# A change to a kernel

A Trainium2 kernel in raw Bass for eight cores. Each change is traced through the code before it is run; then its result is given, and at the end why.

## The inputs

From the reference program:

~~~python
D_MODEL = 1024
BATCH = 8
SEQ = 2048
DEPTH = 1
DEC_BATCH = 128
DEC_SEQ = 4
HG_HEADS = 4
HG_DK = 128
HG_DV = 128
HG_WIDTH = HG_HEADS * HG_DK
GDN_HEADS = 4
GDN_DK = 128
GDN_DV = 128
GDN_QK = GDN_HEADS * GDN_DK
GDN_V = GDN_HEADS * GDN_DV
CONV_W = 4
CONV_CH = 2 * GDN_QK + GDN_V
MEM_LEN = 256
MEM_HEADS = 4
MEM_HD = 128
MEM_WIDTH = MEM_HEADS * MEM_HD
N_BRANCH = 3
FF_RAW = -(-8 * D_MODEL // 3)
FFN_HIDDEN = -(-FF_RAW // 256) * 256
IN_WIDTH = 4 * HG_WIDTH + CONV_CH + GDN_V + 2 * GDN_HEADS + MEM_WIDTH + N_BRANCH * D_MODEL
CHUNK = 64
EPS = 1e-6
F32 = jnp.float32
def setup_inputs(seed: int = 0) -> dict:
    key = jax.random.key(seed)
    ks = iter(jax.random.split(key, 32))
    def nrm(shape, scale):
        return jax.random.normal(next(ks), shape, F32) * scale
    def gain(shape):
        return 1.0 + nrm(shape, 0.05)
    a_log = jnp.log(jax.random.uniform(next(ks), (DEPTH, GDN_HEADS), F32, 1.0, 16.0))
    dtv = jnp.exp(jax.random.uniform(next(ks), (DEPTH, GDN_HEADS), F32,
                                     math.log(1e-3), math.log(1e-1)))
    dt_bias = dtv + jnp.log(-jnp.expm1(-dtv))
    return {
        "x_prompt": nrm((BATCH, SEQ, D_MODEL), 1.0),
        "x_sample": nrm((DEC_BATCH, DEC_SEQ, D_MODEL), 1.0),
        "mem_prompt": nrm((BATCH, MEM_LEN, D_MODEL), 1.0),
        "cache_mem_k": nrm((DEPTH, DEC_BATCH, MEM_LEN, MEM_HEADS, MEM_HD), 1.0),
        "cache_mem_v": nrm((DEPTH, DEC_BATCH, MEM_LEN, MEM_HEADS, MEM_HD), 1.0),
        "state_hgrn": nrm((DEPTH, DEC_BATCH, HG_HEADS, HG_DK, HG_DV), 0.5),
        "state_gdn": nrm((DEPTH, DEC_BATCH, GDN_HEADS, GDN_DK, GDN_DV), 0.1),
        "state_gdn_conv": nrm((DEPTH, DEC_BATCH, CONV_W - 1, CONV_CH), 1.0),
        "hg_lb_logits": nrm((DEPTH + 1, HG_WIDTH), 0.5),
        "g_pre_mix": gain((DEPTH, D_MODEL)),
        "w_in": nrm((DEPTH, D_MODEL, IN_WIDTH), D_MODEL ** -0.5),
        "w_conv": nrm((DEPTH, CONV_W, CONV_CH), 0.5),
        "a_log": a_log,
        "dt_bias": dt_bias,
        "g_hg_out": gain((DEPTH, HG_WIDTH)),
        "g_gdn_out": gain((DEPTH, GDN_DV)),
        "g_mem": gain((DEPTH, D_MODEL)),
        "w_mem_kv": nrm((DEPTH, D_MODEL, 2 * MEM_WIDTH), D_MODEL ** -0.5),
        "w_br_hg": nrm((DEPTH, HG_WIDTH, D_MODEL), HG_WIDTH ** -0.5),
        "w_br_gdn": nrm((DEPTH, GDN_V, D_MODEL), GDN_V ** -0.5),
        "w_br_mem": nrm((DEPTH, MEM_WIDTH, D_MODEL), MEM_WIDTH ** -0.5),
        "w_out": nrm((DEPTH, D_MODEL, D_MODEL), D_MODEL ** -0.5),
        "g_post_mix": gain((DEPTH, D_MODEL)),
        "g_pre_ffn": gain((DEPTH, D_MODEL)),
        "w_ffn_in": nrm((DEPTH, D_MODEL, 2 * FFN_HIDDEN), D_MODEL ** -0.5),
        "w_ffn_out": nrm((DEPTH, FFN_HIDDEN, D_MODEL), FFN_HIDDEN ** -0.5),
        "g_post_ffn": gain((DEPTH, D_MODEL)),
    }
~~~

## The kernel

This version passes the check below. Parts that the changes do not touch are left out, as marked.

~~~python
import numpy as np
import ml_dtypes
import concourse.bass as bass
import concourse.mybir as mybir
from concourse.ap import AP
from concourse.bass_utils import run_bass_kernel_spmd
F32 = mybir.dt.float32
BF16 = mybir.dt.bfloat16
AF = mybir.ActivationFunctionType
ALU = mybir.AluOpType
NCORES = 8
D = 1024
SEQ = 2048
NS = 16
TS = 4
NTOK = SEQ + NS * TS
MEM = 256
FFH = 2816
INW = 7688
EPS = 1e-6
# ... lines 21 to 29 left out
    def up(self, *key):
        self.n += self.step
        if self.filled:
            assert self.count[key] == self.n, (self.sem, key)
        else:
            assert key not in self.count, (self.sem, key)
            self.count[key] = self.n
        return self.sem, self.step
    def at(self, key):
        return self.count[key] if self.filled else 0
# ... lines 40 to 42 left out
    def then_inc(self, sem, step):
        return self
# ... lines 45 to 52 left out
    def wait_ge(self, sig, *key):
        if sig is None:
            return
        value = sig.at(key)
        if self.h is None or value <= self.seen.get(id(sig), 0):
            return
        self.flush()
        self.last = (sig.sem, value)
        self.seen[id(sig)] = value
# ... lines 62 to 70 left out
    def dma(self, out, in_):
        if self.h is None:
            return COUNTING
        self.flush()
        return self.h.dma_start(out=out, in_=in_)
    def mm(self, out, lhsT, rhs, start=True, stop=True):
        if self.h is None:
            return COUNTING
        return self.go(self.h.matmul(out, lhsT=lhsT, rhs=rhs, start=start, stop=stop))
    def tr(self, out, in_, ident):
        if self.h is None:
            return COUNTING
        return self.go(self.h.transpose(out=out, in_=in_, identity=ident))
    def act(self, out, in_, func, **kw):
        if self.h is None:
            return COUNTING
        return self.go(self.h.activation(out=out, in_=in_, func=func, **kw))
    def tt(self, out, in0, in1, op):
        if self.h is None:
            return COUNTING
        return self.go(self.h.tensor_tensor(out=out, in0=in0, in1=in1, op=op))
    def ts(self, out, in0, s1, s2, op0, op1=None):
        if self.h is None:
            return COUNTING
        if op1 is None:
            return self.go(self.h.tensor_scalar(out=out, in0=in0, scalar1=s1, scalar2=None, op0=op0))
        return self.go(self.h.tensor_scalar(out=out, in0=in0, scalar1=s1, scalar2=s2, op0=op0, op1=op1))
    def stt(self, out, in0, scalar, in1, op0, op1):
        if self.h is None:
            return COUNTING
        return self.go(self.h.scalar_tensor_tensor(out=out, in0=in0, scalar=scalar, in1=in1, op0=op0, op1=op1))
    def copy(self, out, in_):
        if self.h is None:
            return COUNTING
        return self.go(self.h.tensor_copy(out=out, in_=in_))
    def memset(self, out, val):
        if self.h is None:
            return COUNTING
        return self.go(self.h.memset(out, val))
# ... lines 110 to 122 left out
    before = e.turn.get(bank, (None,))
# ... lines 124 to 128 left out
        self.off = SB_BASE
        self.n = 0
    def at(self, name, shape, dtype, off):
        per = 2 if dtype == BF16 else 4
        for x in shape[1:]:
            per *= x
        assert off % 32 == 0 and off >= SB_BASE and off + per <= SB_TOP, (name, off, per)
        self.n += 1
        self.off = (off + per + 31) // 32 * 32
        return self.nc.alloc_sbuf_tensor_at("%s_%d" % (name, self.n), list(shape), dtype, offset=off)
    def new(self, name, shape, dtype):
        return self.at(name, shape, dtype, self.off)
# ... lines 141 to 153 left out
def bc_free(t_ap, n):
    ap = [list(x) for x in t_ap.ap]
    if len(ap) >= 2 and ap[-1][1] == 1:
        ap = ap[:-1]
    return AP(t_ap.tensor, t_ap.offset, ap + [[0, n]])
# ... lines 159 to 168 left out
    tt = np.arange(256)[None, :]
# ... lines 170 to 190 left out
def make_level_masks():
    t = np.arange(128)[:, None]
    u = np.arange(128)[None, :]
    ms = []
# ... lines 195 to 198 left out
    return np.concatenate(ms, axis=1).astype(ml_dtypes.bfloat16)
LMASK_ARR = make_level_masks()
TIMES = {
    "period": 28.0,
    "A": (0.0, 2.0, 6.0, 8.0, 10.0, 12.0, 14.0, 17.5, 21.0, 24.5),
    "B": (1.0, 4.0, 10.2, 10.5, 12.5, 14.5),
    "M": (0.0, 2.5, 5.0, 6.4, 8.9, 11.4),
    "M_at": 4.5,
# ... lines 207 to 214 stand in the diff
    "q_at": -3.0,
    "G": (0.0, 2.7),
# ... lines 217 to 246 left out
GTIMES = {
# ... lines 248 to 252 left out
    "P": (-14.3, -12.4, -10.3, -1.1),
    "B": (-97.5, -81.9),
    "N": (-6.4, -1.6, 3.1, 6.5, 8.5),
    "N_at": -114.0,
# ... lines 257 to 262 stand in the diff
    "pe": {},
    "act": {'L': {4: 0.3, 5: 0.4, 0: 1.6, 14: 1.9, 10: 2.2, 1: 2.0}, 'A': {11: 3.1, 6: 2.1, 9: 1.4, 12: 1.5, 1: 0.1}, 'P': {1: 6.1, 3: 1.1, 2: 1.8}, 'G': {2: 1.8, 1: 1.1}, 'R': {5: 0.6, 0: 0.5, 4: 2.9, 7: 2.8}, 'B': {0: 1.0}},
    "dve": {'P': {2: 3.1, 3: 0.1, 1: 1.3, 0: 0.6}, 'A': {1: 0.6, 2: 2.6}, 'L': {11: 2.7, 8: 1.5, 0: 0.3, 14: 0.9}, 'R': {5: 0.8, 2: 1.0, 3: 2.7, 4: 0.2}, 'G': {2: 0.2}},
    "pool": {'B': {0: 2.6, 1: 0.5}, 'A': {9: 2.1, 2: 1.0, 11: 1.1}, 'P': {1: 2.2, 3: 2.8}, 'R': {5: 2.6, 3: 3.3, 4: 1.0, 0: 3.1}, 'L': {2: 0.3, 13: 0.9, 12: 1.4}, 'G': {2: 1.4, 1: 3.6}},
}
def build_program():
    nc = bass.Bass("TRN2", target_bir_lowering=False)
    A = Place(nc)
    def din(name, shape, dt=F32):
        return nc.dram_tensor(name, list(shape), dt, kind="ExternalInput").ap()
    def dout(name, shape, dt=F32):
        return nc.dram_tensor(name, list(shape), dt, kind="ExternalOutput").ap()
    x_prompt = din("x_prompt", [SEQ, D])
    x_sample = din("x_sample", [NS * TS, D])
    mem_prompt = din("mem_prompt", [MEM, D])
# ... lines 278 to 284 left out
    w_hg = din("w_in_hgrn", [128, 8, 2048])
    w_gd = din("w_in_gdn", [128, 4, 8, 512])
    w_ba = din("w_in_gdn_ba", [128, 8, 8])
    w_mq = din("w_in_mem", [128, 8, 512])
# ... lines 289 to 294 left out
    g_mem = din("g_mem", [D])
    w_mem_kv = din("w_mem_kv", [128, 8, 1024])
# ... lines 297 to 303 left out
    w_ffn_out = din("w_ffn_out", [FFH, D])
    g_post_ffn = din("g_post_ffn", [D])
    consts_d = din("consts", [128, NCONST])
# ... lines 307 to 312 stand in the diff
    o_mv = dout("new_mem_v", [MEM, 512])
# ... lines 314 to 321 left out
    PS = [psum[:, 512 * i:512 * i + 512] for i in range(8)]
    PSB = [psum_bf[:, 1024 * i:1024 * i + 1024] for i in range(8)]
    PP = [psum[:, 1024 * i:1024 * i + 1024] for i in range(4)]
    sigs = []
    def sig(name, step=1):
        s = Sig(nc, name, step)
        sigs.append(s)
        return s
    cst = A.new("cst", [128, NCONST], F32)
    lmk = A.new("lmk", [128, 8, 128], BF16)
    ident_bf = A.new("identbf", [128, 128], BF16)
# ... lines 333 to 335 left out
    def C(name, rows=128):
# ... lines 337 to 354 left out
    for name, _, n in VROWS:
# ... lines 356 to 360 left out
    def vc(name, k=0, n=1):
        c0 = VC[name] + k
        return vec[:, c0:c0 + n]
# ... lines 364 to 372 left out
        for name, src, n in VROWS:
# ... lines 374 to 404 left out
    OFF_XNT = A.off
    OFF_OHG = OFF_XNT + 33792
    OFF_OGDN = OFF_OHG + 16896
    OFF_OMEM = OFF_OGDN + 16896
    OFF_MRG = OFF_OMEM + 16896
    OFF_MRG_END = OFF_MRG + 33792
    xnT = A.at("xnT", [128, 8, NTOK], BF16, OFF_XNT)
# ... lines 412 to 422 left out
    wb_ld = [sig("weights_b_k%d" % k, 16) for k in range(8)]
    n_ld = [sig("norm_rows%d" % i, 16) for i in range(3)]
    n_pe = sig("norm_pe")
    n_act = sig("norm_act")
    n_dve = sig("norm_dve")
# ... lines 428 to 435 left out
        for ti in range(N.ntiles):
# ... lines 437 to 440 left out
    def act_norm(e, N):
        def chain(ti):
            rows = rows_of(ti)
            st = lambda c: N.stat[0:rows, c + ti:c + ti + 1]
            e.wait_ge(n_dve, N.tag, "stat0")
            e.wait_ge(n_ld[ti % 3], N.tag, ti)
            if ti >= 2:
                e.wait_ge(n_pe, N.tag, "tr", ti - 2)
            e.act(N.xs[ti % 2][0:rows, :], N.xb[ti % 3][0:rows, :], AF.Square, accum_out=st(0)).then_inc(*n_act.up(N.tag, "sq", ti))
            yield
            e.wait_ge(n_act, N.tag, "sq", ti)
            e.act(st(32), st(0), AF.Ln, scale=1.0 / D, bias=EPS).then_inc(*n_act.up(N.tag, "ln", ti))
            e.wait_ge(n_act, N.tag, "ln", ti)
            e.act(st(64), st(32), AF.Exp, scale=-0.5).then_inc(*n_act.up(N.tag, "rstd", ti))
            yield
        return chain
    def pe_norm(e, N, bank):
        def chain(ti):
            rows = rows_of(ti)
            yield
            yield
            yield
            ps = PSB[bank(n_dve, N.tag, "dst", ti)]
            e.wait_ge(k_dve, "ones")
            e.wait_ge(n_dve, N.tag, "xs", ti)
            for k in range(8):
                t = e.tr(ps[:, k * 128:k * 128 + rows], N.xs[ti % 2][0:rows, k * 128:(k + 1) * 128], ident_bf[0:rows, 0:rows])
            t.then_inc(*n_pe.up(N.tag, "tr", ti))
            yield
            yield
        return chain
    def dve_stat(e, N):
        e.memset(N.stat[:, :], 0.0).then_inc(*n_dve.up(N.tag, "stat0"))
    def dve_norm(e, N, bank_of):
        def chain(ti):
            rows = rows_of(ti)
            yield
            yield
            e.wait_ge(n_act, N.tag, "rstd", ti)
            e.ts(N.xs[ti % 2][0:rows, :], N.xb[ti % 3][0:rows, :], N.stat[0:rows, 64 + ti:65 + ti], None, ALU.mult).then_inc(*n_dve.up(N.tag, "xs", ti))
            yield
            yield
            e.wait_ge(k_dve, "vec")
            e.wait_ge(n_pe, N.tag, "tr", ti)
            ps = PSB[bank_of[N.tag, "dst", ti]]
            e.tt(N.dst[:, :, 128 * ti:128 * ti + rows], ps[:, 0:1024].rearrange("p (k t) -> p k t", k=8)[:, :, 0:rows], bc_free(vc(N.gname, 0, 8), rows), ALU.mult).then_inc(*n_dve.up(N.tag, "dst", ti))
            yield
        return chain
    WG = 256
    Z0 = OFF_OMEM + 16000
# ... lines 491 to 493 left out
    A.off = OFF_OGDN
# ... lines 495 to 497 left out
    wz = A.new("wz", [128, 8, 512], BF16)
    wba = A.new("wba", [128, 8, 8], BF16)
    assert A.off <= Z0
    A.off = Z0
    NX = Norm("x", x_rows, 17, "g_pre_mix", xnT, OFF_OHG)
    assert A.off <= OFF_OGDN
    A.off = Z0
# ... lines 505 to 514 left out
    NT = [[A.new("gNT%d_%d" % (i, c), [128, 4, 128], BF16) for c in range(2)] for i in range(2)]
# ... lines 516 to 518 left out
    A.off = Z1
# ... lines 520 to 525 left out
    A.off = Z2
# ... lines 527 to 535 left out
    zsgS = A.new("gzsgS", [128, 4, 64], F32)
    eGlS = A.new("geGlS", [128, 4, NS], F32)
    gghalf = A.new("gghalf", [128, 1], F32)
# ... lines 539 to 542 left out
    PTF = [PTF0, A.new("gPTF1", [128, 4, 128], BF16)]
# ... lines 544 to 547 left out
    zsg = A.new("gzsg", [128, 4, WG], F32)
# ... lines 549 to 552 left out
    etok = A.new("getok", [128, 2, 8], F32)
# ... lines 554 to 563 left out
    whg = A.at("whg", [128, 8, 2048], BF16, Z1)
    cvs = A.at("gcvs", [128, 12, 64], F32, off_lnv)
    g_pe = sig("gdn_pe")
    g_act = sig("gdn_act")
    g_dve = sig("gdn_dve")
# ... lines 569 to 574 stand in the diff
    g_cvo = [sig("gdn_conv_rows_stored%d" % i, 16) for i in range(2)]
    g_so = sig("gdn_prompt_state_stored", 16)
    GW = [(WG * j, WG, 128, (0, 1), False) for j in range(8)] + [(SEQ, 64, 64, (0,), True)]
# ... lines 578 to 581 left out
    gbk = {}
    def heads(ps, rows, TT):
# ... lines 584 to 601 stand in the diff
    def glate(engine, stream, s):
        return GLAGS[engine].get(stream, {}).get(s, 0.0)
    def gdn_all(e, engine, streams):
        live = {}
        for t, _, (stream, j, s) in sorted((t + glate(engine, x[0], x[2]), n, x) for t, n, x in GSTEPS):
            if stream in streams:
                e.now = t
                if s == 0:
                    live[stream, j] = streams[stream](j)
                next(live[stream, j], None)
        for g in live.values():
            assert next(g, "end") == "end"
    def gdn_bank_end(key):
        name, j, rest = key[0], key[1], key[2:]
# ... lines 616 to 621 stand in the diff
            at = ("dve", "L", 1 + 3 * (rest[0] - 1))
# ... lines 623 to 629 stand in the diff
            at = ("act", "A", rest[0])
        elif name == "cact":
            at = ("dve", "A", 3 + rest[0])
# ... lines 633 to 638 left out
        engine, stream, s = at
        return GAT[stream, j, s] + glate(engine, stream, s)
    def pe_gdn(e):
        rel = {b: (-1000.0, -1000.0) for b in range(8)}
        def bank(sg, *key):
            free = [b for b in range(8) if rel[b][0] <= e.now]
            b = min(free, key=lambda x: (rel[x][1], x))
            end = gdn_bank_end(key)
            rel[b] = (end, end + 3)
            gbk[key] = b
            e.wait_ge(*turn(e, b, sg, *key))
            return PS[b]
# ... lines 651 to 656 stand in the diff
            ps = bank(g_act, "aexp", j)
# ... lines 658 to 665 left out
        def st_g(j):
# ... lines 667 to 670 left out
            for c in cs:
                ts = slice(c * TT, (c + 1) * TT)
# ... lines 673 to 682 left out
        def st_a(j):
# ... lines 684 to 732 left out
            yield
# ... lines 734 to 739 stand in the diff
            for c in cs:
# ... lines 741 to 766 left out
        def st_l(j):
# ... lines 768 to 778 left out
            for k in range(1, K):
# ... lines 780 to 792 left out
                for c in cs:
# ... lines 794 to 802 left out
                    m.then_inc(*g_pe.up("P", j, k, c))
                    yield
        def st_r(j):
# ... lines 806 to 819 stand in the diff
                e.wait_ge(g_dve, "kbg", j, c)
# ... lines 821 to 824 left out
            if not is_s:
                for c in cs:
# ... lines 827 to 833 left out
                    for h in range(4):
                        e.mm(ps[0:TT, h * 128:(h + 1) * 128], PTF[c][0:TT, h, 0:TT], vbt[g][c][0:TT, h, :], start=True, stop=False)
# ... lines 836 to 845 stand in the diff
# ... lines 846 to 853 left out
# ... lines 854 to 861 stand in the diff
                e.wait_ge(g_act, "sq2", j, c)
                e.mm(ps[:, 0:4 * TT], ones_bf[:, :], gsq2[:, c, :, 0:TT]).then_inc(*g_pe.up("nm", j, c))
# ... lines 864 to 870 stand in the diff
            ps = PS[gbk["aexp", j]]
# ... lines 872 to 880 left out
        def st_g(j):
# ... lines 882 to 899 left out
        def st_a(j):
# ... lines 901 to 958 left out
# ... lines 959 to 964 stand in the diff
        def st_l(j):
            (tok0, W, TT, cs, is_s) = GW[j]
            K = 2 if is_s else 7
            yield
            for k in range(1, K):
                nxt = k % 2
                yield
                for c in cs:
# ... lines 973 to 976 left out
                    if k < K - 1:
                        dst = PTb[nxt][c]
                    else:
                        dst = PTF[c]
# ... lines 981 to 984 left out
        def st_r(j):
            (tok0, W, TT, cs, is_s) = GW[j]
            def zt(p):
                e.wait_ge(g_pe, "z", j, p)
                if j > 0:
                    e.wait_ge(g_pool, "og", j - 1, GW[j - 1][3][-1])
                e.act(zsg[:, 2 * p:2 * p + 2, 0:W], two(PS[gbk["zs", j, p]], W), AF.Tanh, scale=0.5).then_inc(*g_act.up("zt", j, p))
# ... lines 992 to 995 left out
            if not is_s:
                for c in cs:
# ... lines 998 to 1001 left out
                    if c == 0:
                        zt(0)
                    yield
                    if c == 0:
# ... lines 1006 to 1013 stand in the diff
                e.act(gsq2[:, c, :, 0:TT], PS[gbk["t1", j, c]][:, 0:4 * TT].rearrange("p (h t) -> p h t", h=4), AF.Square).then_inc(*g_act.up("sq2", j, c))
# ... lines 1015 to 1023 left out
        def st_c(_):
            e.wait_ge(k_dve, "vec")
            e.act(gnA[:, :], vec[0:4, VC["a_log"]:VC["a_log"] + 1], AF.Exp).then_inc(*g_act.up("nA"))
# ... lines 1027 to 1033 stand in the diff
            e.wait_ge(g_act, "aexp", j)
            e.ts(gab[:, :, 0:W], gab[:, :, 0:W], 1e38, None, ALU.min).then_inc(*g_dve.up("cap", j))
# ... lines 1036 to 1071 left out
        def st_a(j):
# ... lines 1073 to 1113 left out
            if j > 0:
# ... lines 1115 to 1120 stand in the diff
            for c in cs:
# ... lines 1122 to 1174 left out
        def st_r(j):
            (tok0, W, TT, cs, is_s) = GW[j]
            g = j % 2
            def zs(p):
                e.wait_ge(g_act, "zt", j, p)
                e.stt(zsg[:, 2 * p:2 * p + 2, 0:W], zsg[:, 2 * p:2 * p + 2, 0:W], 1.0, two(PS[gbk["zs", j, p]], W), ALU.add, ALU.mult).then_inc(*g_dve.up("zs", j, p))
            yield
            if not is_s:
                for c in cs:
# ... lines 1184 to 1189 left out
                    e.tt(gSbf[:, :, :], gtmp[:, :, :], sv, ALU.add).then_inc(*g_dve.up("Sb", j, c))
                    e.tt(gS32[:, :, :], gtmp[:, :, :], sv, ALU.add).then_inc(*g_dve.up("S", j, c))
                    if c == 0:
# ... lines 1193 to 1202 stand in the diff
                e.wait_ge(g_act, "r2", j, c)
                e.stt(gln2[:, c, :, 0:TT], PS[gbk["t1", j, c]][:, 0:4 * TT].rearrange("p (h t) -> p h t", h=4), gghalf[:, 0:1], gln2[:, c, :, 0:TT], ALU.mult, ALU.mult).then_inc(*g_dve.up("t1", j, c))
            yield
        def st_c(_):
# ... lines 1207 to 1215 left out
            e.ts(wcv[:, :, :].rearrange("p j k -> p (j k)"), vc("w_conv", 0, 48), 0.5, None, ALU.mult).then_inc(*g_dve.up("wcv"))
            e.wait_ge(g_dve, "wcv")
            e.tt(dgw[:, :, :], AP(ident_bf, 0, [[128, 128], [0, 48], [1, 128]]), AP(wcv, 0, [[48, 128], [1, 48], [0, 128]]), ALU.mult).then_inc(*g_dve.up("dgw"))
# ... lines 1219 to 1225 stand in the diff
            for i in range(4):
                e.dma(wqkv[:, g, 2 * i:2 * i + 2, :], w_gd[:, g, 2 * i:2 * i + 2, :]).then_inc(*wa_ld[g].up("gdn", i))
        pool_masks(e)
        def st_g(j):
# ... lines 1230 to 1234 left out
            for c in cs:
                e.wait_ge(g_dve, "D1a", j, c)
                e.tt(D1[c][0:TT, :, 0:TT], D1[c][0:TT, :, 0:TT], negb, ALU.add).then_inc(*g_pool.up("D1", j, c))
            if j == 0:
# ... lines 1239 to 1245 stand in the diff
            yield
# ... lines 1247 to 1252 left out
        def st_a(j):
            (tok0, W, TT, cs, is_s) = GW[j]
            def sq(qk):
# ... lines 1256 to 1313 left out
        def st_p(j):
            (tok0, W, TT, cs, is_s) = GW[j]
            N = NT[j % 2]
            for c in cs:
                idb = AP(ident_bf, 0, [[128, TT], [0, 4], [1, TT]])
                e.wait_ge(g_dve, "NT", j, c)
                e.tt(N[c][0:TT, :, 0:TT], N[c][0:TT, :, 0:TT], idb, ALU.add).then_inc(*g_pool.up("NTI", j, c))
            yield
        def st_l(j):
# ... lines 1323 to 1335 stand in the diff
        e.dma(o_gdn_p, gS32[:, :, :]).then_inc(*g_so.up("S"))
    WH = 256
    OFF_MERGE_TH = Z1 + 24576 + 18432
    SQ2 = 128.0 ** -0.5
    A.off = OFF_MRG
# ... lines 1341 to 1354 left out
    A.off = OFF_KEEP_END
# ... lines 1356 to 1361 left out
    wq = A.at("wmq", [128, 8, 512], BF16, OFF_MERGE_TH)
# ... lines 1363 to 1366 left out
    off_khtS = A.off
# ... lines 1368 to 1376 stand in the diff
    qTs = A.new("mqTs", [128, 4, 64], BF16)
# ... lines 1378 to 1384 left out
    A.off = OFF_CT
# ... lines 1386 to 1397 left out
    memnT = A.at("memnT", [128, 8, MEM], BF16, OFF_OGDN)
    mxb = [A.new("mxb%d" % i, [128, D], F32) for i in range(2)]
    kvo = A.at("mkvo", [128, 2, 2, 512], F32, A.off - 8192)
# ... lines 1401 to 1407 stand in the diff
    h_pool = sig("hgrn_pool")
    h_so = sig("hgrn_prompt_state_stored", 16)
    m_pe = sig("mem_pe")
    m_act = sig("mem_act")
    m_dve = sig("mem_dve")
    m_kvo = [sig("mem_%s_stored" % s, 16) for s in "kv"]
    m_ld = [sig("mem_rows_loaded%d" % i, 16) for i in range(2)]
    m_kv = sig("mem_kv_weights_loaded", 16)
    m_wq = sig("mem_q_weights_loaded", 16)
# ... lines 1417 to 1424 left out
    def mix_order():
        steps = []
        def put(t, *step):
            steps.append((t, len(steps), step))
        period = TIMES["period"]
        for stream, start in (("A8", TIMES["A8_at"]), ("K", TIMES["K_at"]), ("a", TIMES["a_at"]), ("q", TIMES["q_at"])):
# ... lines 1431 to 1440 left out
        for stream in "GHkv":
# ... lines 1442 to 1444 left out
        for stream in ("g", "ge", "h", "he", "m", "ve"):
# ... lines 1446 to 1451 left out
    mbk = {}
# ... lines 1453 to 1456 left out
    def run_mix(e, engine, table):
        order = sorted((t + late(engine, stream, s), n, (stream, i, s)) for t, n, (stream, i, s) in MIX)
        for t, _, (stream, i, s) in order:
            f = table.get(stream)
            if f is not None:
                e.now = t
                f(i, s)
    def hw(j):
        return (256 * j, 256, j % 2) if j < 8 else (SEQ, 64, 1)
    def gdn_done(e):
        e.wait_ge(g_pool, "og", 7, 1)
        e.wait_ge(g_act, "r2", 7, 1)
# ... lines 1469 to 1474 stand in the diff
        e.wait_ge(g_so, "S")
# ... lines 1476 to 1479 left out
    def pe_mix(e):
        rel = {b: (-100.0, -100.0) for b in RING}
        def bank(by, sg, *key):
            engine, stream, i, s = by
            end = AT[stream, i, s] + late(engine, stream, s)
            free = [b for b in RING if rel[b][0] <= e.now and (b != 6 or not (TIMES["k_at"] < end and e.now < TIMES["ve_at"]))]
            b = min(free, key=lambda x: (rel[x][1], x))
            rel[b] = (end, end + 3)
            mbk[key] = b
            e.wait_ge(*turn(e, b, sg, *key))
            return PS[b]
# ... lines 1491 to 1529 left out
        def hb(n, s):
# ... lines 1531 to 1565 left out
            elif s == 4:
                ps = bank(("act", "B", n, 4), h_act, "ln", n)
# ... lines 1568 to 1597 stand in the diff
                for h in range(4):
                    for k in range(8):
                        e.wait_ge(m_wq, 7)
# ... lines 1601 to 1745 left out
    def act_mix(e):
# ... lines 1747 to 1781 left out
        def hb(n, s):
# ... lines 1783 to 1797 left out
            elif s == 4:
# ... lines 1799 to 1801 left out
                e.act(hln[:, :], PS[mbk["ln", n]][:, :], AF.Ln, scale=1.0 / 128, bias=EPS).then_inc(*h_act.up("ln", n))
# ... lines 1803 to 1829 stand in the diff
                    e.wait_ge(m_pe, "s", ti - 1, 1)
                e.wait_ge(m_pe, "q", ti)
                e.act(mqT[:, :, :], PS[mbk["q", ti]][:, :].rearrange("p (h t) -> p h t", h=4), AF.Copy, scale=SQ2).then_inc(*m_act.up("q", ti))
# ... lines 1833 to 1847 left out
        def mq(_, s):
# ... lines 1849 to 1887 left out
    def dve_mix(e):
# ... lines 1889 to 1932 left out
        def hb(n, s):
# ... lines 1934 to 1948 left out
            elif s == 5:
# ... lines 1950 to 1953 left out
# ... lines 1954 to 1973 stand in the diff
                    e.wait_ge(m_pe, "s", ti, p)
                    e.nmax(mnmx[:, ti, 2 * p:2 * p + 2], two(PS[mbk["E", ti, p]], 256)).then_inc(*m_dve.up("mx", ti, p))
# ... lines 1976 to 1983 left out
        def gu(u, s):
# ... lines 1985 to 2030 left out
        def ms(_, s):
# ... lines 2032 to 2035 left out
            elif s == 1:
# ... lines 2037 to 2039 left out
                for h in range(4):
                    t = e.ts(sP[:, h, :], sPf[:, h, :], mrd[0:64, 0, h:h + 1], None, ALU.mult)
                t.then_inc(*s_dve.up("P"))
        def mve(_, s):
# ... lines 2044 to 2055 stand in the diff
            if s == 7:
# ... lines 2057 to 2116 left out
        def he(_, s):
# ... lines 2118 to 2121 left out
        def mk(u, s):
# ... lines 2123 to 2126 left out
        def mv(u, s):
# ... lines 2128 to 2139 stand in the diff
        e.wait_ge(s_pool, "DM0")
        run_mix(e, "pool", {"A": ha, "g": gi, "G": gu, "H": hu, "he": he, "k": mk, "v": mv})
        pool_merge_weights(e)
    def sp_mix(e):
        def load(v):
            if v > 1:
                e.wait_ge(s_st[v % 2], v - 2)
            e.dma(s0f[v % 2][:, :, :, :], st_gdn_in[v] if v < 8 else st_hg_in[v - 8]).then_inc(*s_f[v % 2].up(v))
        def store(v):
# ... lines 2149 to 2156 stand in the diff
        e.wait_ge(m_dve, "Vsb", 1)
        e.dma(o_mk.rearrange("(mt p) c -> p mt c", p=128), kvo[:, 0, :, :]).then_inc(*m_kvo[0].up("k"))
        e.dma(o_mv.rearrange("(mt p) c -> p mt c", p=128), kvo[:, 1, :, :]).then_inc(*m_kvo[1].up("v"))
# ... lines 2160 to 2166 left out
    A.off = OFF_MRG_END
# ... lines 2168 to 2211 left out
        for j, (fc, t0, W) in enumerate(MG):
# ... lines 2213 to 2219 left out
        for j, (fc, t0, W) in enumerate(MG):
# ... lines 2221 to 2246 left out
        for j, (fc, t0, W) in enumerate(MG):
# ... lines 2248 to 2264 left out
    A.off = OFF_HNT_END
# ... lines 2266 to 2270 left out
    A.off = OFF_HNT_END
# ... lines 2272 to 2274 left out
    A.off = OFF_WO + 16384
# ... lines 2276 to 2318 left out
        for _ in ffn:
# ... lines 2320 to 2371 left out
        for ti in range(17):
# ... lines 2373 to 2380 left out
        for ti in range(17):
# ... lines 2382 to 2385 left out
    A.off = OFF_H_END
# ... lines 2387 to 2391 left out
    A.off = SB_BASE
# ... lines 2393 to 2650 left out
    R = res.results
# ... lines 2652 to 2654 left out
    mk = np.stack([R[c]["new_mem_k"].reshape(MEM, 4, 128) for c in range(NCORES)], 0)[None]
# ... lines 2656 to 2663 left out
~~~

## The check

Each version is built for the chip and then run in the instruction-level simulator with its race detector on. The run must end, and the outputs must be finite and agree with the reference within bounds. A version can fail by a data race, a semaphore race, a deadlock, NaN or inf, wrong values, a read of memory that it has not written, or a refusal by the build. The simulator fills memory that was never written with NaN and refuses most reads of bytes that still belong to an earlier tile.

## Change 1, to the kernel above

~~~diff
--- before.py
+++ after.py
@@ -207,8 +207,8 @@
     "M_pitch": 14.6,
     "A8": (0.0, 1.2, 3.2, 5.2, 7.2, 9.2, 11.2, 13.2, 15.2, 18.2),
     "A8_at": -29.4,
-    "K": (-0.2, 3.4, 8.4, 12.4, 16.4),
-    "K_at": -27.0,
+    "K": (-14.0,),
+    "K_at": 0.0,
     "a": (-0.6, 5.5),
     "a_at": -5.4,
     "q": (-5.4,),
@@ -257,6 +257,8 @@
     "N_pitch": 5.4,
     "N2_at": -65.2,
     "N2_pitch": 9.1,
+    "ends": (0.0, 0.0, 0.0, 0.0, 0.0, 0.0, 0.0, 0.0, 0.0, 0.0, 0.0, 0.0, 0.0, 0.0, 0.0, 0.0, 0.0, 0.0, 0.0, 0.0, 0.0, 0.0, 0.0, 0.0),
+    "K": (495.0, 505.0, 545.0, 550.0),
     "C": (-113.2, -105.4, -76.1, -32.8),
 }
 GLAGS = {
@@ -307,6 +309,9 @@
     lmask_d = din("lmasks", [128, 1024], BF16)
     w_ffn_in_h = nc.dram_tensor("w_ffn_in_h", [22, 128, 8, 2, 128], BF16, kind="Internal").ap()
     w_ffn_out_h = nc.dram_tensor("w_ffn_out_h", [22, 128, D], BF16, kind="Internal").ap()
+    w_hg_h = nc.dram_tensor("w_hg_h", [8, 128, 2048], BF16, kind="Internal").ap()
+    w_kv_h = nc.dram_tensor("w_kv_h", [8, 128, 1024], BF16, kind="Internal").ap()
+    w_mq_h = nc.dram_tensor("w_mq_h", [8, 128, 512], BF16, kind="Internal").ap()
     y_prompt = dout("y_prompt", [SEQ, D])
     y_sample = dout("y_sample", [NS * TS, D])
     o_mk = dout("new_mem_k", [MEM, 512])
@@ -569,6 +574,7 @@
     g_pool = sig("gdn_pool")
     c_in = sig("ffn_in_cast", 16)
     c_out = sig("ffn_out_cast", 16)
+    c_mix = sig("second_stage_weights_cast", 16)
     g_wz = sig("gdn_z_weights_loaded", 16)
     g_ba = sig("gdn_gate_weights_loaded", 16)
     g_crow = sig("gdn_conv_rows_loaded", 16)
@@ -584,18 +590,23 @@
         return ps[0:rows, :].rearrange("p (h t) -> p h t", h=4)[:, :, 0:TT]
     def two(ps, W):
         return ps[:, :].rearrange("p (c t) -> p c t", c=2)[:, :, 0:W]
+    GENDS = (0, 1, 7, 8)
     def gdn_order():
         steps = []
         for stream in "LRGAPB":
             for j in range(len(GW)):
+                at = GTIMES["period"] * j
+                if j in GENDS:
+                    at += GTIMES["ends"][4 * "LRGAPB".index(stream) + GENDS.index(j)]
                 for s, t in enumerate(GTIMES[stream]):
-                    steps.append((GTIMES["period"] * j + t, len(steps), (stream, j, s)))
+                    steps.append((at + t, len(steps), (stream, j, s)))
         for ti in range(NX.ntiles):
             for s, t in enumerate(GTIMES["N"]):
                 at = GTIMES["N_at"] + GTIMES["N_pitch"] * ti if ti < 2 else GTIMES["N2_at"] + GTIMES["N2_pitch"] * (ti - 2)
                 steps.append((at + t, len(steps), ("N", ti, s)))
-        for s, t in enumerate(GTIMES["C"]):
-            steps.append((t, len(steps), ("C", 0, s)))
+        for stream in "CK":
+            for s, t in enumerate(GTIMES[stream]):
+                steps.append((t, len(steps), (stream, 0, s)))
         return steps
     GSTEPS = gdn_order()
     GAT = {step: t for t, _, step in GSTEPS}
@@ -616,6 +627,12 @@
         if name == "x":
             at = ("dve", "N", 4)
             j = rest[0]
+        elif name == "m":
+            at = ("dve", "K", 1)
+            j = 0
+        elif name == "kvo":
+            at = ("act", "K", 2 + j)
+            j = 0
         elif name in ("T", "P"):
             at = ("dve" if name == "T" and rest[1] == 1 else "act", "L", 2 + 3 * (rest[0] - 1) + rest[1])
         elif name == "V":
@@ -623,7 +640,7 @@
         elif name == "vn":
             at = ("act", "R", 1 + 2 * rest[0])
         elif name == "zs":
-            at = ("dve", "R", 1 + rest[0] if j < 8 else 1)
+            at = ("dve", "R", 1 + rest[0]) if j < 8 else ("dve", "A", 12)
         elif name == "S":
             at = ("dve", "R", 2 + 2 * rest[0])
         elif name == "cx":
@@ -651,6 +668,15 @@
         def norm_bank(sg, *key):
             bank(sg, *key)
             return gbk[key]
+        def zproj(j, p):
+            (tok0, W, TT, cs, is_s) = GW[j]
+            ps = bank(g_dve, "zs", j, p)
+            e.wait_ge(g_wz, 3)
+            for hh in range(2):
+                h = 2 * p + hh
+                for k in range(8):
+                    m = e.mm(ps[:, hh * 256:hh * 256 + W], wz[:, k, h * 128:(h + 1) * 128], xnT[:, k, tok0:tok0 + W], start=(k == 0), stop=(k == 7))
+            m.then_inc(*g_pe.up("z", j, p))
         def st_b(j):
             (tok0, W, TT, cs, is_s) = GW[j]
             e.wait_ge(n_dve, "x", "dst", min(2 * j + 1, 16))
@@ -734,6 +760,28 @@
             qs(1)
             yield
             yield
+            if is_s:
+                zproj(j, 0)
+                zproj(j, 1)
+            yield
+        def st_k(_):
+            yield
+            for ti in range(2):
+                bank(n_dve, "m", "dst", ti)
+                e.wait_ge(n_dve, "m", "xs", ti)
+                for k in range(8):
+                    m = e.tr(PSB[gbk["m", "dst", ti]][:, k * 128:(k + 1) * 128], mxs[ti][:, k * 128:(k + 1) * 128], ident_bf[:, :])
+                m.then_inc(*n_pe.up("m", "tr", ti))
+            yield
+            e.wait_ge(n_dve, "m", "dst", 1)
+            for mt in range(2):
+                for i in range(2):
+                    ps = bank(m_act, "kvo", mt, i)
+                    for k in range(8):
+                        e.wait_ge(m_kv, 7)
+                        m = e.mm(ps[:, :], memnT[:, k, mt * 128:(mt + 1) * 128], wkv[:, k, i * 512:(i + 1) * 512], start=(k == 0), stop=(k == 7))
+                    m.then_inc(*m_pe.up("kvo", mt, i))
+                yield
         def st_p(j):
             (tok0, W, TT, cs, is_s) = GW[j]
             e.wait_ge(g_dve, "kn", j)
@@ -806,14 +854,6 @@
             (tok0, W, TT, cs, is_s) = GW[j]
             K = 2 if is_s else 7
             g = j % 2
-            def zproj(p):
-                ps = bank(g_dve, "zs", j, p)
-                e.wait_ge(g_wz, 3)
-                for hh in range(2):
-                    h = 2 * p + hh
-                    for k in range(8):
-                        m = e.mm(ps[:, hh * 256:hh * 256 + W], wz[:, k, h * 128:(h + 1) * 128], xnT[:, k, tok0:tok0 + W], start=(k == 0), stop=(k == 7))
-                m.then_inc(*g_pe.up("z", j, p))
             for c in cs:
                 ps = bank(g_act, "nw", j, c)
                 e.wait_ge(g_act, "P", j, K - 1, c)
@@ -836,10 +876,10 @@
                         m = e.mm(ps[0:TT, h * 128:(h + 1) * 128], nwT[c][:, h, 0:TT], gSbf[:, h, :], start=False, stop=True)
                     m.then_inc(*g_pe.up("u", j, c))
                     if c == 0:
-                        zproj(0)
+                        zproj(j, 0)
                     yield
                     if c == 0:
-                        zproj(1)
+                        zproj(j, 1)
                     oT = bank(g_dve, "t1", j, c)
                     e.wait_ge(g_act, "vn", j, c)
                     e.wait_ge(g_dve, "Aqk", j, c)
@@ -854,8 +894,6 @@
                     m.then_inc(*g_pe.up("o", j, c))
                     yield
             else:
-                zproj(0)
-                zproj(1)
                 return
             for c in cs:
                 ps = bank(g_act, "ln2", j, c)
@@ -864,7 +902,7 @@
             yield
             yield
             yield
-        gdn_all(e, "pe", {"L": st_l, "R": st_r, "G": st_g, "A": st_a, "P": st_p, "B": st_b, "N": pe_norm(e, NX, norm_bank)})
+        gdn_all(e, "pe", {"L": st_l, "R": st_r, "G": st_g, "A": st_a, "P": st_p, "B": st_b, "N": pe_norm(e, NX, norm_bank), "K": st_k})
     def act_gdn(e):
         def st_b(j):
             (tok0, W, TT, cs, is_s) = GW[j]
@@ -959,6 +997,28 @@
             rq(1)
             yield
             yield
+            if is_s:
+                for p in range(2):
+                    e.wait_ge(g_pe, "z", j, p)
+                    e.act(zsgS[:, 2 * p:2 * p + 2, :], two(PS[gbk["zs", j, p]], W), AF.Tanh, scale=0.5).then_inc(*g_act.up("zt", j, p))
+            yield
+        def st_k(_):
+            e.wait_ge(n_dve, "m", "stat0")
+            for ti in range(2):
+                e.wait_ge(m_ld[ti], ti)
+                e.act(mxs[ti][:, :], mxb[ti][:, :], AF.Square, accum_out=mstat[:, 0, ti:ti + 1]).then_inc(*n_act.up("m", "sq", ti))
+            e.wait_ge(n_act, "m", "sq", 1)
+            e.act(mstat[:, 1, :], mstat[:, 0, :], AF.Ln, scale=1.0 / D, bias=EPS).then_inc(*n_act.up("m", "ln"))
+            e.wait_ge(n_act, "m", "ln")
+            e.act(mstat[:, 2, :], mstat[:, 1, :], AF.Exp, scale=-0.5).then_inc(*n_act.up("m", "rstd"))
+            yield
+            yield
+            for mt in range(2):
+                for i in range(2):
+                    e.wait_ge(n_dve, "m", "xs", 1)
+                    e.wait_ge(m_pe, "kvo", mt, i)
+                    e.act(kvo[:, i, mt, :], PS[gbk["kvo", mt, i]][:, :], AF.Copy).then_inc(*m_act.up("kvo", mt, i))
+                yield
         def st_p(j):
             for s in range(4):
                 yield
@@ -1006,8 +1066,6 @@
                         zt(1)
                     yield
             else:
-                zt(0)
-                zt(1)
                 return
             for c in cs:
                 e.wait_ge(g_pe, "o", j, c)
@@ -1027,7 +1085,7 @@
             yield
             act_consts(e)
             yield
-        gdn_all(e, "act", {"L": st_l, "R": st_r, "G": st_g, "A": st_a, "P": st_p, "B": st_b, "N": act_norm(e, NX), "C": st_c})
+        gdn_all(e, "act", {"L": st_l, "R": st_r, "G": st_g, "A": st_a, "P": st_p, "B": st_b, "N": act_norm(e, NX), "C": st_c, "K": st_k})
     def dve_gdn(e):
         def st_b(j):
             (tok0, W, TT, cs, is_s) = GW[j]
@@ -1115,6 +1173,32 @@
                 e.wait_ge(g_pe, "ktr", j - 1)
             e.tt(knT[:, :, 0:W], cact[:, 4:8, 0:W], glnv[:, :, 0:W], ALU.mult).then_inc(*g_dve.up("kn", j))
             yield
+            if is_s:
+                for p in range(2):
+                    e.wait_ge(g_act, "zt", j, p)
+                    z = zsgS[:, 2 * p:2 * p + 2, :]
+                    e.stt(z, z, 1.0, two(PS[gbk["zs", j, p]], W), ALU.add, ALU.mult).then_inc(*g_dve.up("zs", j, p))
+                e.wait_ge(g_dve, "zs", j, 1)
+                e.ts(zsgS[:, :, :], zsgS[:, :, :], gghalf[:, 0:1], None, ALU.mult).then_inc(*g_dve.up("zsg", j))
+            yield
+        def st_k(_):
+            e.wait_ge(g_pe, "c", 8, 5)
+            e.memset(mstat[:, :, :], 0.0).then_inc(*n_dve.up("m", "stat0"))
+            for ti in range(2):
+                e.wait_ge(n_act, "m", "rstd")
+                e.ts(mxs[ti][:, :], mxb[ti][:, :], mstat[:, 2, ti:ti + 1], None, ALU.mult).then_inc(*n_dve.up("m", "xs", ti))
+            yield
+            for ti in range(2):
+                e.wait_ge(n_pe, "m", "tr", ti)
+                ps = PSB[gbk["m", "dst", ti]][:, :].rearrange("p (k t) -> p k t", k=8)
+                e.tt(memnT[:, :, 128 * ti:128 * ti + 128], ps, bc_free(vc("g_mem", 0, 8), 128), ALU.mult).then_inc(*n_dve.up("m", "dst", ti))
+            yield
+            for mt in range(2):
+                e.wait_ge(g_pe, "Gbc", 8, 0)
+                e.wait_ge(g_act, "etok", 8)
+                e.wait_ge(m_act, "kvo", mt, 1)
+                e.copy(Vsb[:, mt, :], kvo[:, 1, mt, :]).then_inc(*m_dve.up("Vsb", mt))
+                yield
         def st_p(j):
             (tok0, W, TT, cs, is_s) = GW[j]
             g = j % 2
@@ -1193,10 +1277,6 @@
                         zs(1)
                     yield
             else:
-                zs(0)
-                zs(1)
-                e.wait_ge(g_dve, "zs", j, 1)
-                e.ts(zsgS[:, :, :], zsg[:, :, 0:W], gghalf[:, 0:1], None, ALU.mult).then_inc(*g_dve.up("zsg", j))
                 return
             yield
             for c in cs:
@@ -1219,7 +1299,7 @@
             yield
             dve_bounds(e)
             yield
-        gdn_all(e, "dve", {"L": st_l, "R": st_r, "G": st_g, "A": st_a, "P": st_p, "B": st_b, "N": dve_norm(e, NX, gbk), "C": st_c})
+        gdn_all(e, "dve", {"L": st_l, "R": st_r, "G": st_g, "A": st_a, "P": st_p, "B": st_b, "N": dve_norm(e, NX, gbk), "C": st_c, "K": st_k})
     def pool_gdn(e):
         e.dma(wba[:, :, :], w_ba).then_inc(*g_ba.up("ba"))
         for g in range(3):
@@ -1239,7 +1319,12 @@
                 for i in range(4):
                     e.dma(wz[:, 2 * i:2 * i + 2, :], w_gd[:, 3, 2 * i:2 * i + 2, :]).then_inc(*g_wz.up(i))
                 e.dma(crow[:, :, :, :], st_conv_in).then_inc(*g_crow.up("crow"))
-            for k in range(max(3 * j - 3, 0), min(3 * j, 22)):
+            if 1 <= j <= 4:
+                for k in (2 * j - 2, 2 * j - 1):
+                    e.dma(w_hg_h[k], w_hg[:, k, :]).then_inc(*c_mix.up("hg", k))
+                    e.dma(w_kv_h[k], w_mem_kv[:, k, :]).then_inc(*c_mix.up("kv", k))
+                    e.dma(w_mq_h[k], w_mq[:, k, :]).then_inc(*c_mix.up("mq", k))
+            for k in range(max(4 * j - 12, 0), min(4 * j - 8, 22)):
                 e.dma(w_ffn_in_h[k], w_ffn_in[k]).then_inc(*c_in.up(k))
                 e.dma(w_ffn_out_h[k], w_ffn_out[128 * k:128 * k + 128, :]).then_inc(*c_out.up(k))
             yield
@@ -1323,13 +1408,21 @@
             if GW[j][4]:
                 e.wait_ge(g_pe, "qs", 8, 1, 1)
                 e.wait_ge(g_dve, "kn", 8)
+                e.wait_ge(c_mix, "mq", 7)
                 for k in range(8):
-                    e.dma(whg[:, k, :], w_hg[:, k, :]).then_inc(*wb_ld[k].up("hgrn"))
+                    e.dma(whg[:, k, :], w_hg_h[k]).then_inc(*wb_ld[k].up("hgrn"))
+                e.wait_ge(g_pe, "z", 7, 1)
+                e.wait_ge(g_pe, "z", 8, 1)
+                for k in range(8):
+                    e.dma(wkv[:, k, :], w_kv_h[k]).then_inc(*m_kv.up(k))
             yield
         gdn_all(e, "pool", {"L": st_l, "R": st_r, "G": st_g, "A": st_a, "P": st_p})
     def sp_gdn(e):
         e.wait_ge(g_act, "cvo", 7, 5)
         e.dma(o_conv_p, cvp[:, :, :]).then_inc(*g_cvo[0].up(7))
+        e.wait_ge(g_pe, "c", 8, 5)
+        for ti in range(2):
+            e.dma(mxb[ti][:, :], mem_prompt[128 * ti:128 * ti + 128, :]).then_inc(*m_ld[ti].up(ti))
         e.wait_ge(g_act, "cvo", 8, 5)
         e.dma(o_conv_s, cvs[:, :, :]).then_inc(*g_cvo[1].up(8))
         e.wait_ge(g_dve, "S", 7, 1)
@@ -1368,9 +1461,9 @@
     khtS = A.new("hkhtS", [64, 4, 128], BF16)
     vS = A.new("hvS", [64, 512], BF16)
     thgS = A.new("hthgS", [128, 4, 64], F32)
+    mqT = A.new("mqT", [128, 4, 128], BF16)
     KT = A.new("mKT", [128, 4, MEM], BF16)
     Vsb = A.new("mVsb", [128, 2, 512], BF16)
-    mqT = A.new("mqT", [128, 4, 128], BF16)
     mP = A.new("mP", [128, 4, MEM], BF16)
     mPT = A.at("mPT", [128, 8, 128], BF16, A.off - 2048)
     mO = A.new("mO", [128, 512], BF16)
@@ -1401,7 +1494,8 @@
     mxs = [A.new("mxs%d" % i, [128, D], BF16) for i in range(2)]
     mstat = A.new("mstat", [128, 3, 2], F32)
     assert A.off <= OFF_OMEM
-    wkv = A.at("wkv", [128, 8, 1024], BF16, OFF_OMEM)
+    wkv = A.at("wkv", [128, 8, 1024], BF16, A.off)
+    assert A.off <= Z0
     h_pe = sig("hgrn_pe")
     h_act = sig("hgrn_act")
     h_dve = sig("hgrn_dve")
@@ -1469,6 +1563,8 @@
         e.wait_ge(g_pe, "nm", 7, 1)
         e.wait_ge(g_dve, "zsg", 8)
         e.wait_ge(g_act, "zt", 8, 1)
+        e.wait_ge(m_act, "kvo", 1, 1)
+        e.wait_ge(m_dve, "Vsb", 1)
         e.wait_ge(g_pe, "z", 8, 1)
         e.wait_ge(g_cvo[0], 7)
         e.wait_ge(g_cvo[1], 8)
@@ -1568,30 +1664,13 @@
                 e.wait_ge(h_act, "sq", n)
                 e.mm(ps[:, :], ones_bf[:, :], hsq[:, :]).then_inc(*h_pe.up("nm", n))
         def kv(_, s):
-            if s == 1:
-                for ti in range(2):
-                    bank(("dve", "K", 0, 1), n_dve, "m", "dst", ti)
-                    e.wait_ge(n_dve, "m", "xs", ti)
+            for p in range(2):
+                ps = bank(("act", "K", 0, 0), m_act, "KT", p)
+                for hh in range(2):
+                    h = 2 * p + hh
                     for k in range(8):
-                        m = e.tr(PSB[mbk["m", "dst", ti]][:, k * 128:(k + 1) * 128], mxs[ti][:, k * 128:(k + 1) * 128], ident_bf[:, :])
-                    m.then_inc(*n_pe.up("m", "tr", ti))
-            elif s == 2:
-                e.wait_ge(n_dve, "m", "dst", 1)
-                for p in range(2):
-                    ps = bank(("act", "K", 0, 2), m_act, "KT", p)
-                    for hh in range(2):
-                        h = 2 * p + hh
-                        for k in range(8):
-                            e.wait_ge(m_kv, 7)
-                            m = e.mm(ps[:, 256 * hh:256 * hh + 256], wkv[:, k, h * 128:(h + 1) * 128], memnT[:, k, :], start=(k == 0), stop=(k == 7))
-                    m.then_inc(*m_pe.up("KT", p))
-            elif s >= 3:
-                mt = s - 3
-                for i in range(2):
-                    ps = bank(("act", "K", 0, s), m_act, "kvo", mt, i)
-                    for k in range(8):
-                        m = e.mm(ps[:, :], memnT[:, k, mt * 128:(mt + 1) * 128], wkv[:, k, i * 512:(i + 1) * 512], start=(k == 0), stop=(k == 7))
-                    m.then_inc(*m_pe.up("kvo", mt, i))
+                        m = e.mm(ps[:, 256 * hh:256 * hh + 256], wkv[:, k, h * 128:(h + 1) * 128], memnT[:, k, :], start=(k == 0), stop=(k == 7))
+                m.then_inc(*m_pe.up("KT", p))
         def mp(ti, s):
             if s == 0:
                 ps = bank(("act", "M", ti, 0), m_act, "q", ti)
@@ -1803,27 +1882,9 @@
                 e.wait_ge(h_act, "ln", n)
                 e.act(hln[:, :], hln[:, :], AF.Exp, scale=-0.5).then_inc(*h_act.up("rstd", n))
         def kv(_, s):
-            if s == 0:
-                e.wait_ge(n_dve, "m", "stat0")
-                for ti in range(2):
-                    e.wait_ge(m_ld[ti], ti)
-                    if ti:
-                        e.wait_ge(n_act, "m", "sq", 0)
-                    e.act(mP[:, :, :].rearrange("p h m -> p (h m)"), mxb[ti][:, :], AF.Square, accum_out=mstat[:, 0, ti:ti + 1]).then_inc(*n_act.up("m", "sq", ti))
-                e.wait_ge(n_act, "m", "sq", 1)
-                e.act(mstat[:, 1, :], mstat[:, 0, :], AF.Ln, scale=1.0 / D, bias=EPS).then_inc(*n_act.up("m", "ln"))
-                e.wait_ge(n_act, "m", "ln")
-                e.act(mstat[:, 2, :], mstat[:, 1, :], AF.Exp, scale=-0.5).then_inc(*n_act.up("m", "rstd"))
-            elif s == 2:
-                for p in range(2):
-                    e.wait_ge(m_pe, "KT", p)
-                    e.act(KT[:, 2 * p:2 * p + 2, :], two(PS[mbk["KT", p]], 256), AF.Copy).then_inc(*m_act.up("KT", p))
-            elif s >= 3:
-                mt = s - 3
-                for i in range(2):
-                    e.wait_ge(n_dve, "m", "xs", 1)
-                    e.wait_ge(m_pe, "kvo", mt, i)
-                    e.act(kvo[:, i, mt, :], PS[mbk["kvo", mt, i]][:, :], AF.Copy).then_inc(*m_act.up("kvo", mt, i))
+            for p in range(2):
+                e.wait_ge(m_pe, "KT", p)
+                e.act(KT[:, 2 * p:2 * p + 2, :], two(PS[mbk["KT", p]], 256), AF.Copy).then_inc(*m_act.up("KT", p))
         def mp(ti, s):
             if s == 0:
                 if ti > 0:
@@ -1954,20 +2015,6 @@
                 e.wait_ge(m_kvo[0], "k")
                 e.wait_ge(m_kvo[1], "v")
                 e.tt(ohgT[:, :, 128 * n:128 * n + 128], hln[:, :].rearrange("p (h t) -> p h t", h=4), thg_2[g][:, :, 128 * ti:128 * ti + 128], ALU.mult).then_inc(*h_dve.up("o", n))
-        def kv(_, s):
-            if s == 0:
-                for ti in range(2):
-                    e.wait_ge(n_act, "m", "rstd")
-                    e.ts(mxs[ti][:, :], mxb[ti][:, :], mstat[:, 2, ti:ti + 1], None, ALU.mult).then_inc(*n_dve.up("m", "xs", ti))
-            elif s == 1:
-                for ti in range(2):
-                    e.wait_ge(n_pe, "m", "tr", ti)
-                    src = PSB[mbk["m", "dst", ti]][:, :].rearrange("p (k t) -> p k t", k=8)
-                    e.tt(memnT[:, :, 128 * ti:128 * ti + 128], src, bc_free(vc("g_mem", 0, 8), 128), ALU.mult).then_inc(*n_dve.up("m", "dst", ti))
-            elif s >= 3:
-                mt = s - 3
-                e.wait_ge(m_act, "kvo", mt, 1)
-                e.copy(Vsb[:, mt, :], kvo[:, 1, mt, :]).then_inc(*m_dve.up("Vsb", mt))
         def mp(ti, s):
             if s == 1:
                 for p in range(2):
@@ -2044,12 +2091,11 @@
             e.wait_ge(s_pe, "pv", 7)
             e.ts(omemT[:, :, SEQ:SEQ + 64], PS[6][:, 0:256].rearrange("p (h t) -> p h t", h=4), 0.5, None, ALU.mult).then_inc(*s_dve.up("oms"))
         gdn_done(e)
-        e.memset(mstat[:, :, :], 0.0).then_inc(*n_dve.up("m", "stat0"))
         e.memset(mden[:, :, :], 0.0)
         e.ts(hghalf[:, :], vc("g_hg", 0, 4), 0.25, None, ALU.mult).then_inc(*h_dve.up("ghalf"))
         e.memset(hS32[:, :, :], 0.0)
         e.memset(hSbf[:, :, :], 0.0).then_inc(*h_dve.up("S00"))
-        run_mix(e, "dve", {"A": ha, "a": hs, "B": hb, "K": kv, "M": mp, "G": gu, "ge": ge, "H": hu, "he": he, "k": mk, "m": ms, "ve": mve})
+        run_mix(e, "dve", {"A": ha, "a": hs, "B": hb, "M": mp, "G": gu, "ge": ge, "H": hu, "he": he, "k": mk, "m": ms, "ve": mve})
     def pool_mix(e):
         def ha(j, s):
             tok0, W, g = hw(j)
@@ -2128,12 +2174,10 @@
             if u < 6:
                 load_c(10 + u)
         gdn_done(e)
-        for k in range(8):
-            e.dma(wkv[:, k, :], w_mem_kv[:, k, :]).then_inc(*m_kv.up(k))
         for v in range(2):
             load_b(v)
         for k in range(8):
-            e.dma(wq[:, k, :], w_mq[:, k, :]).then_inc(*m_wq.up(k))
+            e.dma(wq[:, k, :], w_mq_h[k]).then_inc(*m_wq.up(k))
         for i in range(2):
             m = e.memset(DM[i][:, :, :, :], 0.0)
         m.then_inc(*s_pool.up("DM0"))
@@ -2149,8 +2193,6 @@
             e.wait_ge(s_dve, "S0u", v, 1)
             e.dma(o_gdn_s[v] if v < 8 else o_hg_s[v - 8], s0f[v % 2][:, :, :, :]).then_inc(*s_st[v % 2].up(v))
         gdn_done(e)
-        for ti in range(2):
-            e.dma(mxb[ti][:, :], mem_prompt[128 * ti:128 * ti + 128, :]).then_inc(*m_ld[ti].up(ti))
         load(0)
         load(1)
         e.wait_ge(m_act, "kvo", 1, 1)
~~~

### Trace

1. The diff, hunk by hunk.
- `TIMES["K"]` shrinks to one step; `GTIMES` gains 24 zeros in `ends` and a four-step `K`.
- Three internal DRAM tensors `w_hg_h`, `w_kv_h`, `w_mq_h`, and a semaphore `c_mix`.
- `gdn_order` adds `ends` and stream K; `gdn_bank_end` gains `m` and `kvo` and moves `zs` of window 8 to `("dve","A",12)`.
- PE: `zproj` is hoisted; window 8's z moves from R to the end of A; `st_k` is new; `kv` keeps only KT.
- ACT and DVE: zt, zs, zsg of window 8 go to A and work on `zsgS`; `st_k` takes the memory norm, kvo and Vsb.
- Pool: casts for the second stage, re-indexed FFN casts, `whg` and `wkv` loads from bf16 copies.
- SP: `mxb` loads move into `sp_gdn`.
- Space: `mqT` moves before `KT`; `wkv` moves to follow `mstat`. `gdn_done` gains two waits.

2. `ends`: six streams times four windows gives a largest index of 4*5+3 = 23, which fits 24 entries. All are 0.0, so nothing shifts.

3. Step counts. `K` has four times. PE `st_k` yields once, once after the transposes, and twice in the `mt` loop: four. ACT and DVE also yield four times. `("act","K",2+j)` with key `("kvo",mt,i)` gives j = mt, hence steps 2 and 3, which match ACT. `("m","dst",ti)` maps to DVE step 1, which matches.

4. Does A have room for a new segment? `assert next(g, "end") == "end"` would fail if A had no spare step, and `GAT["A",8,12]` needs thirteen entries. The A times are left out. `GLAGS` for ACT holds `'A': {..., 12: 1.5}`, which points to a step 12. On DVE `cact` ends at steps 3 to 8, with kn some steps later, so a segment at 12 is plausible. Nothing printed contradicts it.

5. Space in bytes from OFF_OGDN. `memnT` 0 to 4096; `mxb` 4096 to 12288; `kvo` starts at A.off-8192, the same bytes as `mxb`; `mxs` 12288 to 16384; `mstat` 24 padded to 32, ending at 16416; the assert against OFF_OMEM (16896) holds. `wkv` is 8*1024*2 = 16384, ending at 32800. Z0 is 16896+16000 = 32896. The new assert holds by 96 bytes.

6. What lived there? The first-stage weights start at OFF_OGDN: `wqkv` (three groups of 8*512*2, 24576 in all), `wz` 8192, `wba` 128, sum 32896, equal to Z0. So `memnT`, `mxb`, `mxs` and `mstat` lie on `wqkv`, and `wkv` lies on the end of `wqkv`, on `wz` and on 32 bytes of `wba`.

7. Is `wqkv` dead when `mxb` arrives? SP waits `g_pe, "c", 8, 5`. The Trainium skill's TensorE page says MATMULs start and complete in program order, so this covers all earlier projections. DVE waits the same before the `mstat` memset; ACT writes `mxs` only after `stat0`, hence after it too. That closes.

8. Is `wz` dead when `wkv` arrives? Pool waits `z 7 1` and `z 8 1`. Both are needed, because window 8's z in A may precede window 7's in R. `wba` is read in stream B, long before A 8 ends. That closes.

9. The norm chain. ACT writes the squares to `mxs[ti]`, with column ti of `mstat` as accumulator. `sq 1` is waited before Ln, `ln` before Exp, and DVE waits `rstd` before rewriting `mxs`. The transposes wait `xs ti`, and `memnT` is written after `tr ti`. ACT's `kvo` write over `mxb` waits `xs 1`, after DVE's last read. The transposes fill 1024 bf16 columns, exactly one 2 KiB bank.

10. Casts. For j = 1 to 4, k runs 0,1 to 6,7. `c_mix` takes 24 DMAs; key `("mq",7)` is the last, value 384, so the wait needs every increment. The DMA page gives casts to the GpSimd queue, which issues these. FFN casts: j = 2 gives range(0,0), j = 3 gives 0 to 3, j = 7 gives 16 to 19, j = 8 gives 20 and 21: all 22. The load of `wq` from `w_mq_h` comes later on Pool, after the same wait.

11. Can Pool's new waits deadlock? The hunk starts at line 1323, directly under `def st_l(j):`, so the loads stand in step 0 of L 8. Pool then blocks until `z 7 1` and `z 8 1`. Afterwards Pool has mainly R work, since its L has no more content. z itself needs `wz`, `xnT` and a bank, and Pool owns no PSUM bank; but z also stands behind PE's earlier work, which may wait on Pool. G, A and P work of window 8 feeds L and should already be issued. ACT's `zt` for window 7 waits `og 6`, but `zproj(1)` does not wait on `zt` of its own window. PE's K step 2 at 545 waits `m_kv 7`; z must precede it on PE. The period and the R times are left out, so that order is not shown, but no printed line reverses it.

12. z of window 8. ACT writes Tanh into `zsgS` from PSUM; DVE waits `zt`, combines in place, waits `zs 8 1` (which also covers p = 0) and scales into `zsgS`. The dropped `og` wait guarded `zsg`, which is no longer touched. `g_act zt`, `g_dve zsg` and `g_pe z` keep their keys for `gdn_done`.

13. Does moving KT after kvo break the guard on `ohgT`? The DVE write to `ohgT` waits `m_kvo` stores, and in the old order KT preceded kvo on PE. `ohgT` plausibly lies at OFF_OGDN, because this wait protects `kvo`. KT now reads `memnT` and `wkv` later, in the mix. However, DVE's `o` follows ACT's rstd, which follows PE's `nm`. KT is at -14 while B starts at 29.0, so KT precedes `nm 0` on PE and completes first. That transitive chain orders the write after the read.

14. `omemT` lies at OFF_OMEM, under most of `wkv`. Its prompt writes follow scores that need KT; its sample write waits `s_pe, "pv", 7`, far later on PE. KT's dropped waits `m_kv 7` and `m dst 1` were already made by PE in `st_k`.

15. `Vsb` is now written while the first stage runs. It lies after OFF_KEEP_END over first-stage buffers. DVE waits `Gbc 8 0` and `etok 8`, which name the plausible old owners. The offsets are left out, so other readers or later writers of these bytes cannot be excluded. Moving `mqT` (1024 bytes) ahead shifts KT and Vsb and leaves `mP` in place, which looks chosen for this overlay. `mP` is no longer scratch.

16. Removed blocks. The `mstat` memset moved with its `stat0` key; `m_ld`, `m_kv`, `n_pe m`, `m_act kvo` and `m_dve Vsb` are each raised once, by the same engine as before. SP's later store of `kvo` still waits `kvo 1 1` and `Vsb 1`.

17. Weighing. No printed line gives a certain fault. The remaining risks are the `Vsb` overlay (a race), the unseen schedule (a deadlock), and the A step count (a build assertion). The riskiest visible access is the `wkv` load over `wz`, closed by `e.wait_ge(g_pe, "z", 7, 1)` and `e.wait_ge(g_pe, "z", 8, 1)`. The forecast is that the version passes, with a data race at `Vsb` as the likeliest alternative.

Verdict before the run: it passes the check (chance of passing: 73 in 100).

### Result

The version passed the check.

## Why change 1 passed

A near version failed with a data race:

~~~text
RaceCondition: Single-core race (core 0)
WRITE(wkv_162_204) without proper synchronization with prior op READ(wz_13_55) which is PE instruction #3839, but this WRITE is only synchronized with PE instructions through #3786. The current op is SDMA packets on SWDGE queue 0 (qPoolDynamic) engines 0,1,2,3,4,5,6,7,8,9,10,11,12,13,14,15 (#111 on engine 0).
Prior Instruction I-4188 :  PE Matmult out=[dt.float32@psum_set+3072:[[4096, 128], [1, 256]]] in=[dt.bfloat16@xnT_7_49_set+1792:[[16896, 128], [1, 256]], dt.bfloat16@wz_13_55_set:[[4096, 128], [1, 128]]] start_tensor_calc=True stop_tensor_calc=False tile_size=(128, 128) tile_position=(0, 0) 
[cut]
~~~

From that version to this one:

~~~diff
--- before.py
+++ after.py
@@ -1412,4 +1412,5 @@
                 for k in range(8):
                     e.dma(whg[:, k, :], w_hg_h[k]).then_inc(*wb_ld[k].up("hgrn"))
+                e.wait_ge(g_pe, "z", 7, 1)
                 e.wait_ge(g_pe, "z", 8, 1)
                 for k in range(8):
~~~

The riskiest edit puts `wkv` at `A.off` after `mstat`. With `wqkv`, `wz` and `wba` laid in that order from `OFF_OGDN` (the first allocation is left out), `wz` covers bytes 24576 to 32768 and `wkv` bytes 16416 to 32800, so `wkv` covers all of `wz`. Both `z` windows must therefore have finished reading before the Pool DMA writes.

The diff moves window 8's `zproj` from stream R to the end of A, so on PE it can be issued before window 7's, which stays in R. PE completes matmuls in program order (the Trainium skill's TensorE page), so a wait for `z 8 1` covers only what was issued before it.

The near version lacks just `e.wait_ge(g_pe, "z", 7, 1)`. Its message names the pair: the write of `wkv_162_204` against PE instruction #3839 reading `wz_13_55`, with synchronisation only through #3786. That matmul reads `xnT` at offset 1792 = 7 × 256, 256 wide, with `wz` at its start: window 7, head 0. It is 53 PE instructions past the last one covered.

The added wait on window 7's second projection covers both of its halves. Window 8's z is issued earlier on PE (through #3786 at the latest), so the same wait covers it too, and `wait_ge` emits nothing for the retained `z 8 1`, whose value is already in `seen`. The simulator found no race in this version; no run on a chip is shown.

The trace in hindsight. Step 8 decided it: "Both are needed, because window 8's z in A may precede window 7's in R." The near version confirms that `z 8 1` alone is not enough, with #3786 covered and #3839 not. "Both are needed" is too strong: in that order `z 7 1` comes last on PE and covers window 8 as well. The recounts hold: 32800 against 32896 leaves 96 bytes, 24 casts × 16 = 384, and 22 FFN casts. 

Steps 4, 11, 13 and 15 rested on left-out lines or a guess: the A step count, the issue order, where `ohgT` lies, and what `Vsb` lies on. The pass settles for the simulator that the build asserts hold, that Pool's new waits do not deadlock and that the `Vsb` overlay raises no race; it does not show where `ohgT` lies.

To carry over. When a change loads a buffer over weights and also moves one window's reads to another stream, check that the wait covers the reader issued last on the engine, not the one with the highest window number.
